# A change to a kernel

A Trainium2 kernel in raw Bass for eight cores. Each change is traced through the code before it is run; then its result is given, and at the end why.

## The inputs

From the reference program:

~~~python
D_MODEL = 1024
BATCH = 1
SEQ = 512
DEPTH = 1
N_META = 16
MLA_HEADS = 8
QK_NOPE_DIM = 128
QK_ROPE_DIM = 64
V_HEAD_DIM = 128
Q_LORA_RANK = 384
KV_LORA_RANK = 256
ROPE_THETA = 10000.0
Q_BLOCK = 128
SOFTMAX_SCALE = (QK_NOPE_DIM + QK_ROPE_DIM) ** -0.5
D_ATTN = MLA_HEADS * V_HEAD_DIM
SSM_HEADS = 16
SSM_HEAD_DIM = 64
SSM_GROUPS = 2
HEADS_PER_GROUP = SSM_HEADS // SSM_GROUPS
SSM_STATE = 128
SSM_CONV = 4
CHUNK = 128
D_SSM = SSM_HEADS * SSM_HEAD_DIM
D_XBC = D_SSM + 2 * SSM_GROUPS * SSM_STATE
D_MIX = D_ATTN + D_SSM
D_FF = 2816
FFN_CONV = 3
EPS = 1e-6
IN_SPLITS = (Q_LORA_RANK, KV_LORA_RANK, QK_ROPE_DIM, D_SSM, D_XBC, SSM_HEADS)
D_IN = sum(IN_SPLITS)
kernel_name = 'hymba_mla_ssd_convffn_layer'
_drawn_inputs = setup_inputs
def setup_inputs(seed: int = 0) -> dict:
    key = jax.random.key(seed)
    ks = jax.random.split(key, 26)
    f32 = jnp.float32
    def nrm(k, shape, scale):
        return scale * jax.random.normal(k, shape, f32)
    def gain(k, n):
        return 1.0 + 0.05 * jax.random.normal(k, (DEPTH, n), f32)
    dt0 = jnp.exp(jax.random.uniform(ks[17], (DEPTH, SSM_HEADS), f32, math.log(1e-3), math.log(1e-1)))
    return {
        'x': nrm(ks[0], (BATCH, SEQ, D_MODEL), 1.0),
        'meta_tokens': nrm(ks[1], (N_META, D_MODEL), 1.0),
        'norm_mix_pre': gain(ks[2], D_MODEL),
        'norm_mix_post': gain(ks[3], D_MODEL),
        'norm_ffn_pre': gain(ks[4], D_MODEL),
        'norm_ffn_post': gain(ks[5], D_MODEL),
        'w_in': nrm(ks[6], (DEPTH, D_MODEL, D_IN), D_MODEL ** -0.5),
        'q_a_norm': gain(ks[7], Q_LORA_RANK),
        'w_uq': nrm(ks[8], (DEPTH, Q_LORA_RANK, MLA_HEADS, QK_NOPE_DIM + QK_ROPE_DIM), Q_LORA_RANK ** -0.5),
        'kv_a_norm': gain(ks[9], KV_LORA_RANK),
        'w_ukv': nrm(ks[10], (DEPTH, KV_LORA_RANK, MLA_HEADS, QK_NOPE_DIM + V_HEAD_DIM), KV_LORA_RANK ** -0.5),
        'attn_out_norm': gain(ks[11], D_ATTN),
        'ssm_conv_w': nrm(ks[12], (DEPTH, SSM_CONV, D_XBC), SSM_CONV ** -0.5),
        'ssm_conv_b': nrm(ks[13], (DEPTH, D_XBC), 0.02),
        'ssm_dt_bias': dt0 + jnp.log(-jnp.expm1(-dt0)),
        'ssm_A_log': jnp.log(jax.random.uniform(ks[14], (DEPTH, SSM_HEADS), f32, 1.0, 16.0)),
        'ssm_D': 1.0 + 0.1 * jax.random.normal(ks[15], (DEPTH, SSM_HEADS), f32),
        'ssm_norm': gain(ks[16], D_SSM),
        'w_out': nrm(ks[18], (DEPTH, D_MIX, D_MODEL), D_MIX ** -0.5),
        'w_up': nrm(ks[19], (DEPTH, D_MODEL, 2 * D_FF), D_MODEL ** -0.5),
        'ffn_conv_w': nrm(ks[20], (DEPTH, FFN_CONV, 2 * D_FF), FFN_CONV ** -0.5),
        'ffn_conv_b': nrm(ks[21], (DEPTH, 2 * D_FF), 0.02),
        'w_down': nrm(ks[22], (DEPTH, D_FF, D_MODEL), D_FF ** -0.5),
    }
def setup_inputs(seed=0):
    import zlib
    import numpy as np
    out = dict(_drawn_inputs(seed))
    spreads = {}
    factors = {'ssm_conv_b': 3.247, 'ffn_conv_b': 3.312}
    for name, (base, spread) in spreads.items():
        noise = np.random.default_rng([zlib.crc32(name.encode()), seed]).standard_normal(out[name].shape)
        drawn = base * np.exp(spread * noise) if base else spread * noise
        out[name] = __import__('jax').numpy.asarray(drawn.astype(out[name].dtype))
    for name, factor in factors.items():
        out[name] = (out[name] * factor).astype(out[name].dtype)
    return out
~~~

## The kernel

This version passes the check below. Parts that the changes do not touch are left out, as marked.

~~~python
from contextlib import ExitStack
import concourse.bass as bass
import numpy as np
from concourse import mybir
F32 = mybir.dt.float32
F32R = mybir.dt.float32r
BF16 = mybir.dt.bfloat16
ALU = mybir.AluOpType
ACT = mybir.ActivationFunctionType
AX = mybir.AxisListType
P = 128
BANK = 512
CORES = 8
D, SEQ, META = 1024, 512, 16
TOK = META + SEQ
OWN = SEQ // CORES
HALO = 2
WIN = OWN + HALO
W0 = TOK - WIN
HALF = TOK // 2
KD = D // P
HEADS, NOPE, ROPE, DV = 8, 128, 64, 128
R_Q, R_KV = 384, 256
KQ, KKV = R_Q // P, R_KV // P
SCALE = float(NOPE + ROPE) ** -0.5
SH, SP, GROUPS, STATE, TAPS = 16, 64, 2, 128, 4
D_SSM = SH * SP
XT = D_SSM // P
HG = SH // GROUPS
GC = HG * SP
CT = XT + 2 * GROUPS
PAST = 4
KEYT = PAST + 1
# ... lines 34 to 44 left out
V_QA = V_PRE + KD
V_KVA = V_QA + KQ
V_ATT = V_KVA + KKV
V_SN = V_ATT + HEADS
V_FF = V_SN + XT
V_CW = V_FF + KD
# ... lines 51 to 57 left out
STREAM = (
    [("kd", KD * 80, True), ("kv0", D, True)]
# ... lines 60 to 65 left out
    + [(f"z{k}", D, True) for k in range(KD)]
    + [(f"uv{i}", 4 * KKV * DV, False) for i in range(2)]
    + [(f"xs{m}", D, True) for m in range(XT)]
    + [(f"out{k}", D, True) for k in range(2 * KD)]
# ... lines 70 to 72 left out
AT = {name: i for i, (name, _, _) in enumerate(STREAM)}
SPLITS = [name for name, _, split in STREAM if split]
SPLIT_AT = {name: j for j, name in enumerate(SPLITS)}
SLOTS = 9
PARTS = 7
EXTRA = 8
FFN = AT["up0"]
X2_BANKS = (6, 7, 0, 1)
LEAD = 4
# ... lines 82 to 84 left out
    if i < FFN + EXTRA:
        return SLOTS + i - FFN
    turn = (i - FFN - EXTRA) % (SLOTS + EXTRA)
    return (FFN + turn) % SLOTS if turn < SLOTS else turn
def part_at(j):
# ... lines 90 to 103 stand in the diff
            return ctx.enter_context(nc.semaphore(name))
        top = [(nc.sbuf_base + 63) // 64 * 64]
        def size(shape, dt):
            n = 4 if dt != BF16 else 2
# ... lines 108 to 118 left out
        ident = fixed("ident", [P, P])
        ident_bf = fixed("ident_bf", [P, P], BF16)
        ones = fixed("ones", [P, P])
        after = fixed("after", [P, P])
        upto = fixed("upto", [WIN, WIN])
# ... lines 124 to 127 left out
        skip_b = fixed("skip_b", [WIN, SH])
# ... lines 129 to 132 left out
        smt = fixed("ssm_cols", [P, KEYT, 48])
        dtm = fixed("dt_past", [P, 2, PAST, SH])
        w_st = fixed("state_weights", [P, PAST, SH])
        acs = fixed("acs", [WIN, 2, SH])
        exp_a = fixed("exp_a", [SH, 1])
        rstd_kv = fixed("rstd_kv", [P, TOK])
        o_x = top[0]
        xhi = fixed("x_hi", [P, KD, TOK], F32R)
        xlo = fixed("x_lo", [P, KD, TOK], F32R)
        o_x_end = top[0]
        whi = [fixed(f"weights_hi_{i}", [P, D], F32R) for i in range(PARTS)]
# ... lines 144 to 159 left out
        x32 = at("x32", [P, KD, TOK], 0)
        sqk = [at(f"x_square_{k}", [P, TOK], 8 + k) for k in range(KD)]
        sqsum = at("x_square_sum", [P, TOK], 16)
        kvr = at("kv_raw", [P, KKV, TOK], 0)
        kvsq = at("kv_square", [P, KKV, TOK], 2)
# ... lines 165 to 173 left out
        dt_a = at("dt_a", [SH, TOK], 10)
        dt_b = at("dt_b", [SH, TOK], 11)
        probs_t = at("probs_t", [P, KEYT, ROWS], 0, F32R)
        probs = [at(f"probs_{i}", [RW, TOK], 5 + i) for i in range(2)]
        o_lat = at("o_lat", [P, KKV, ROWS], 23)
        probs_lo = at("probs_lo", [P, PAST, ROWS], 8, F32R)
        kv_hi = at("kv_hi", [P, KKV, TOK], 18, F32R)
        kv_lo = at("kv_lo", [P, KKV, TOK], 12, F32R)
        qlat_hi = at("q_lat_hi", [P, KKV, ROWS], 20, F32R)
        qlat_lo = at("q_lat_lo", [P, KKV, ROWS], 23, F32R)
        kv_tok_lo = at("kv_tok_lo", [P, KEYT, R_KV], 14, F32R)
        o_n = at("o_rows_normed", [WIN, HEADS * DV], 9)
        kv_t = at("kv_t", [P, KKV, TOK], 12)
# ... lines 187 to 193 left out
        qlat = at("q_lat_t", [P, KKV, ROWS], 23)
        mask32 = at("score_mask_32", [WIN, TOK], 23)
        attn_hi = at("attn_hi", [P, HEADS, WIN], 0, F32R)
        attn_lo = at("attn_lo", [P, HEADS, WIN], 1, F32R)
        attn_t = at("attn_t", [P, HEADS, WIN], 2)
        acs_mov = at("acs_moving", [WIN, SH, WIN], 0)
        dec = at("decay", [WIN, SH, WIN], 26)
        skip_d = at("skip_diagonal", [WIN, SH, WIN], 16)
# ... lines 202 to 216 left out
        x2t = late("x2_t", [P, KD, WIN])
# ... lines 218 to 234 left out
        ps = ctx.enter_context(nc.psum_tensor("ps", [P, 8, BANK], F32))
        s_x = [sem(f"x_landed_{k}") for k in range(KD)]
        s_vec, s_tab, s_xw, s_gain, s_h1_own, s_out = (
            sem(n) for n in ("vectors_landed", "tables_landed", "x_window_landed", "gains_landed", "h1_own_landed",
# ... lines 239 to 245 stand in the diff
        s_xhi, s_xhia, s_xlo, s_sq, s_sqadd = (
            sem(n) for n in ("x_hi", "x_hi_scalar", "x_lo", "x_squared", "x_squares_added"))
        s_ss, s_rstd, s_rt, s_rtc = sem("x_square_sums"), sem("rstd"), sem("rstd_turned"), sem("rstd_t")
        s_evac = sem("tile_copied")
        s_dtx, s_dtl, s_dt, s_dtt, s_smt = (
            sem(n) for n in ("dt_biased", "dt_log", "dt_ready", "dt_turned", "dt_cols"))
# ... lines 252 to 258 stand in the diff
        s_qrc, s_qpe, s_qturn, s_uqc = (
            sem(n) for n in ("q_rows_copied", "q_pe_rotated", "q_heads_turned", "q_heads_copied"))
        s_crow, s_cturn = sem("c_rows_copied"), sem("c_turned")
        s_qlc, s_qlhi, s_qllo = sem("q_lat_copied"), sem("q_lat_hi"), sem("q_lat_lo")
        s_kvhi, s_kvlo, s_kthi, s_ktlo = sem("kv_hi"), sem("kv_lo"), sem("kv_tok_hi"), sem("kv_tok_lo")
        s_plo = sem("probs_lo")
        s_S, s_max, s_exp, s_P, s_T, s_pt = (
            sem(n) for n in ("scores_ready", "max_ready", "exps_ready", "probs_ready", "probs_turned", "probs_t"))
        s_ztanh, s_zs = sem("z_tanh"), sem("z_silu")
        s_ol, s_olc = sem("o_lat_done"), sem("o_lat_copied")
        s_on, s_aturn, s_at, s_ahi, s_alo = (
            sem(n) for n in ("o_rows_normed", "o_turned", "attn_t", "attn_hi", "attn_lo"))
        s_conv, s_tanh, s_silu = sem("conv_done"), sem("conv_tanh"), sem("silu_ready")
        s_bturn, s_btok = sem("b_turned"), sem("b_tok_ready")
        s_xturn, s_xw_tok, s_xdte, s_st = (
            sem(n) for n in ("xs_turned", "xs_tok_copied", "xs_weighted", "state_done"))
        s_stc = sem("state_copied")
        s_amov, s_seg, s_dect, s_decx, s_dec2, s_skipd, s_cb, s_M = (
            sem(n) for n in ("acs_moving", "segments", "segments_subtracted", "decays", "decays_times_dt",
                             "skip_diagonal", "cb_ready", "mix_ready"))
        s_ydiag, s_yo, s_yg, s_yn, s_yt, s_ytc, s_shi, s_slo = (
            sem(n) for n in ("y_diag", "y_off_scaled", "y_gated", "y_normed", "y_turned",
                             "ssm_t", "ssm_hi", "ssm_lo"))
        s_mix, s_mixsq, s_mixb, s_ysq2, s_yb = (
            sem(n) for n in ("mix_half_done", "mix_squared", "mix_bias", "y_half_squared", "y_bias"))
        s_rpost, s_h1, s_h1sq, s_h1sum, s_rff, s_diag, s_h1t, s_x2 = (
            sem(n) for n in ("rstd_post", "h1_ready", "h1_squared", "h1_squares_added", "rstd_ffn", "rstd_ffn_diagonal",
                             "h1_turned", "x2_t"))
        s_fconv, s_fth, s_actf = (sem(n) for n in ("ffn_conv", "ffn_tanh", "act_ready"))
        s_vtap = sem("value_tap")
        s_rlast, s_y, s_ygain = sem("rstd_last"), sem("y_out_ready"), sem("y_half_by_gain")
        def slot_of(name):
            return slot_at(AT[name]), len(before(slot_at, AT[name]))
# ... lines 292 to 294 left out
        def used(name):
            return s_used, AT[name] + 1
        def block_of(name):
            return ring[slot_of(name)[0]][:, 0:STREAM[AT[name]][1]]
        def lower_of(name):
            return wlo[slot_of(name)[0]][:, 0:STREAM[AT[name]][1]]
        def pair(b, r=P, w=HALF):
# ... lines 302 to 308 left out
        WHOLE = ((0, HALF), (HALF, TOK))
        TILES = [("kd", 80, WHOLE), ("kv0", P, WHOLE), ("kv1", P, WHOLE), ("B0", P, WHOLE), ("B1", P, WHOLE),
                 ("C0", P, ((TOK - CWIN, TOK),)), ("C1", P, ((TOK - CWIN, TOK),))] + \
                [(f"xs{m}", P, WHOLE) for m in range(XT)]
        TILE = {name: n for n, (name, _, _) in enumerate(TILES)}
        CONVS = ["B0", "B1", "C0", "C1"] + [f"xs{m}" for m in range(XT)]
        CONV_CH = {"B0": XT, "B1": XT + 1, "C0": XT + 2, "C1": XT + 3} | {f"xs{m}": m for m in range(XT)}
# ... lines 316 to 321 left out
        def _(sp):
            def load(i):
                name, n, _ = STREAM[i]
# ... lines 325 to 331 left out
            for k in range(1, KD):
# ... lines 333 to 338 left out
            sp.dma_start(skip_b[:, :], skip.broadcast_to([WIN, SH])).then_inc(s_tab, 16)
            for i in range(2, AT["xs0"]):
                load(i)
            sp.dma_start(xw[:, :], x_win).then_inc(s_xw, 16)
            for i in range(AT["xs0"], AT["out2"]):
                load(i)
            sp.wait_ge(s_alo, 1)
            for e in (0, 1, 5, 6):
                load(AT[f"up{e}"])
            for i in range(AT["out2"], AT["out4"]):
                load(i)
            sp.wait_ge(s_M, 1)
            load(AT["up2"])
            for i in range(AT["out4"], AT["out8"]):
                load(i)
            sp.wait_ge(s_alo, 1)
            sp.dma_start(gain_b[:, :, :], gains.unsqueeze(0).broadcast_to([P, 2, D])).then_inc(s_gain, 16)
            for i in range(AT["out8"], AT["up0"]):
                load(i)
            sp.wait_ge(s_ydiag, GROUPS)
            load(AT["up4"])
            load(AT["up7"])
            sp.wait_ge(s_yn, GROUPS)
            load(AT["up3"])
            for i in range(AT["up8"], len(STREAM)):
# ... lines 364 to 370 left out
        def _(pool):
            n = [0]
            def step(ins):
                ins.then_inc(s_pool, 1)
# ... lines 375 to 398 stand in the diff
            for t in (ident, ident_bf):
                step(pool.affine_select(out=t[:, :], in_=t[:, :], compare_op=ALU.not_equal, fill=1.0, base=0,
                                        pattern=[[-1, P]], channel_multiplier=1))
            step(pool.affine_select(out=after[:, :], in_=after[:, :], compare_op=ALU.is_gt, fill=0.0, base=0,
                                    pattern=[[-1, P]], channel_multiplier=1))
            step(pool.affine_select(out=upto[:, :], in_=upto[:, :], compare_op=ALU.is_ge, fill=0.0, base=0,
# ... lines 405 to 409 left out
            for b in range(2):
                step(pool.tensor_copy(swap[:, b * H2:(b + 1) * H2], ident[0:ROPE, (1 - b) * H2:(2 - b) * H2]))
            step(pool.tensor_copy(pick_bf[:, :].rearrange("p (h q) -> p h q", q=WIN),
                                  ident_bf[0:WIN, 0:WIN].unsqueeze(1).broadcast_to([WIN, HEADS, WIN])))
            pool.wait_ge(s_vec, 16)
            step(pool.tensor_scalar(vech[:, :], vec[:, V_CW:V_CW + (TAPS + 1) * CT], 0.5, None, ALU.mult))
            step(pool.tensor_scalar(vecf[:, 0:FTAPS, :], vec[:, V_FW:V_FW + FTAPS * CF]
                                    .rearrange("p (w c) -> p w c", w=FTAPS)[:, :, 0:KF], 0.5, None, ALU.mult))
            step(pool.tensor_scalar(vecf[:, FTAPS, :], vec[:, V_FB:V_FB + KF], 0.5, None, ALU.mult))
# ... lines 419 to 453 stand in the diff
            n = [0]
            def step(ins):
                ins.then_inc(s_act, 1)
                n[0] += 1
            def done():
                act.wait_ge(s_act, n[0])
            made = [0]
            def upper_upto(last, lead=LEAD):
                while made[0] <= ahead(last, lead):
                    j = made[0]
                    made[0] += 1
                    w = STREAM[AT[SPLITS[j]]][1]
                    act.wait_ge(*landed(SPLITS[j]))
                    if before(part_at, j):
                        act.wait_ge(s_used, AT[SPLITS[before(part_at, j)[-1]]] + 1)
                    sc.activation(whi[part_at(j)][:, 0:w], block_of(SPLITS[j]), ACT.Copy).then_inc(s_hi, 1)
# ... lines 470 to 477 left out
            def rstd_of_parts(dst, last, bias, bias_ready, squared, signal):
                act.wait_ge(*bias_ready)
                act.wait_ge(*squared)
                step(sc.activation(dst, last, ACT.Ln, scale=1.0 / D, bias=bias))
# ... lines 482 to 485 left out
            for k in range(KD):
                act.wait_ge(s_x[k], 16)
                if k % 2:
                    sc.activation(xhi[:, k, :], x32[:, k, :], ACT.Copy, scale=vec[:, V_PRE + k:V_PRE + k + 1])\
                        .then_inc(s_xhia, 1)
                sc.activation(sqk[k][:, :], x32[:, k, :], ACT.Square).then_inc(s_sq, 1)
# ... lines 492 to 499 left out
            step(sc.activation(rstd_t[:, 0:1], ps[0:WIN, 6, 0:1], ACT.Copy))
            sc.activation(rstd_t[:, 1:2], ps[0:WIN, 6, 0:1], ACT.Copy, scale=0.5).then_inc(s_rtc, 1)
# ... lines 502 to 506 left out
            step(sc.activation(exp_a[:, :], vec[0:SH, V_AL:V_AL + 1], ACT.Exp))
            sc.activation(dt_b[:, :], dt_b[:, :], ACT.Ln, bias=1.0).then_inc(s_dtl, 1)
            upper_upto(SPLIT_AT["q1"])
            act.wait_ge(s_evac, TILE["kv0"] + 1)
            sc.activation(kvsq[:, 0, :], kvr[:, 0, :], ACT.Square).then_inc(s_kvsq, 1)
            upper_upto(SPLIT_AT["q3"])
            act.wait_ge(*used("q3"))
            done()
            step(sc.activation(q_tm[:, :], ps[0:WIN, 7, 0:R_Q], ACT.Copy, scale=rstd_t[:, 0:1]))
# ... lines 516 to 520 left out
            sc.activation(q_n[:, :], q_tm[:, :], ACT.Copy, scale=col(ST_RQ, WIN)).then_inc(s_qn, 1)
            act.wait_ge(s_evac, TILE["kv1"] + 1)
            sc.activation(kvsq[:, 1, :], kvr[:, 1, :], ACT.Square).then_inc(s_kvsq, 1)
            upper_upto(SPLIT_AT["C0"])
# ... lines 525 to 527 left out
            step(sc.activation(smt[:, 0:PAST, :], ps[:, 6, 0:PAST * 48].rearrange("p (t c) -> p t c", c=48), ACT.Copy))
            sc.activation(smt[0:WIN, PAST, :], ps[0:WIN, 6, PAST * 48:KEYT * 48], ACT.Copy).then_inc(s_smt, 1)
            act.wait_ge(s_qt, 1)
            for k in range(KQ):
                ins = sc.activation(q_nt[:, k, :], ps[:, 7, k * WIN:(k + 1) * WIN], ACT.Copy,
# ... lines 533 to 535 left out
            sc.activation(w_st[:, :, :], ps[:, 6, 0:PAST * SH].rearrange("p (t h) -> p t h", h=SH), ACT.Exp)\
                .then_inc(s_wexp, 1)
            step(sc.activation(acs[:, 0, :], ps[0:WIN, 6, PAST * SH:KEYT * SH], ACT.Copy))
            sc.activation(acs[:, 1, :], ps[0:WIN, 6, PAST * SH:KEYT * SH], ACT.Exp).then_inc(s_wexp, 1)
# ... lines 540 to 547 left out
            upper_upto(SPLIT_AT["C1"])
            act.wait_ge(*used("C1"))
            act.wait_ge(s_qn, 1)
            sc.activation(c_rows[:, :], ps[0:CWIN, 2, 0:GROUPS * STATE], ACT.Copy).then_inc(s_crow, 1)
            act.wait_ge(s_kvturn, 1)
            step(sc.activation(kv_tok[:, 0:2, :], ps[:, 4, :].rearrange("p (t c) -> p t c", c=R_KV), ACT.Copy))
# ... lines 554 to 559 stand in the diff
                act.wait_ge(*used(f"uq{2 * b + 2}"))
                sc.activation(q_rows[:, b * BANK:(b + 1) * BANK], ps[0:WIN, 4 + b, :], ACT.Copy).then_inc(s_qrc, 1)
                if b == 0:
                    upper_upto(SPLIT_AT["z2"], 0)
            act.wait_ge(s_qturn, 1)
            sc.activation(two(qpe[:, :]), pair(3, ROPE), ACT.Copy).then_inc(s_uqc, 1)
            for b in range(2):
                act.wait_ge(s_qturn, b + 2)
                sc.activation(qnope[:, b * HALF:(b + 1) * HALF], ps[:, 4 + b, 0:HALF], ACT.Copy).then_inc(s_uqc, 1)
            tanh_of("C0", WIN)
            tanh_of("C1", WIN)
            upper_upto(SPLIT_AT["z3"], 0)
            act.wait_ge(*used("uk1"))
            sc.activation(two(qlat[:, 1, :]), pair(3), ACT.Copy).then_inc(s_qlc, 1)
            act.wait_ge(s_qlc, KKV)
            for ct in range(KKV):
                sc.activation(qlat_hi[:, ct, :], qlat[:, ct, :], ACT.Copy).then_inc(s_qlhi, 1)
            act.wait_ge(s_dect, 1)
            sc.activation(dec[:, :, :], dec[:, :, :], ACT.Exp).then_inc(s_decx, 1)
            def turned(r):
                act.wait_ge(s_T, r + 1)
                w = rows(r)
                step(sc.activation(probs_t[:, 0:PAST, RW * r:RW * r + w],
                                   ps[:, 4, 0:PAST * w].rearrange("p (t q) -> p t q", q=w), ACT.Copy))
                sc.activation(probs_t[0:TOK - PAST * P, PAST, RW * r:RW * r + w], ps[0:TOK - PAST * P, 5, 0:w],
                              ACT.Copy).then_inc(s_pt, 1)
            for r in range(RT + 1):
# ... lines 587 to 595 left out
                if r < RT:
                    upper_upto(SPLIT_AT["z0"] + min(7, 2 * r + 3))
                if r == 1:
                    act.wait_ge(s_kvtok, 1)
                    sc.activation(kv_tok_hi[:, 0:PAST, :], kv_tok[:, 0:PAST, :], ACT.Copy).then_inc(s_kthi, 1)
                    sc.activation(kv_tok_hi[0:TOK - PAST * P, PAST, :], kv_tok[0:TOK - PAST * P, PAST, :], ACT.Copy)\
# ... lines 602 to 606 left out
            upper_upto(SPLIT_AT["xs1"])
            for ct in range(KKV):
                for h in range(2):
                    act.wait_ge(s_ol, 2 * ct + h + 1)
                    sc.activation(o_lat[:, ct, h * HALF:(h + 1) * HALF], ps[:, 2 * ct + h, 0:HALF], ACT.Copy)\
# ... lines 612 to 618 left out
            sc.activation(two(o_n[:, :]), o_rows, ACT.Copy, scale=col(ST_OSQ + 1, WIN)).then_inc(s_on, 1)
            upper_upto(SPLIT_AT["xs2"])
            sc.preload_act_table(ACT.Tanh)
            def xs_copies(m):
                act.wait_ge(s_xturn, m + 1)
                sc.activation(xs_tok[:, m * P:(m + 1) * P], ps[0:WIN, 5, 0:P], ACT.Copy).then_inc(s_xw_tok, 1)
            def state_copy(d):
                act.wait_ge(s_st, d + 1)
                sc.activation(state[:, 2 * d * P:2 * (d + 1) * P], ps[:, 6, 0:2 * P], ACT.Copy).then_inc(s_stc, 1)
            for m in range(XT + 2):
                upper_upto(SPLIT_AT["xs0"] + m + 2 if m <= XT else SPLIT_AT["out5"])
                if m < XT:
                    tanh_of(f"xs{m}")
                if m == 0:
                    act.wait_ge(s_bturn, 1)
                    sc.activation(b_tok[:, :, 0:STATE], ps[:, 4, :].rearrange("p (t c) -> p t c", c=P), ACT.Copy)\
                        .then_inc(s_btok, 1)
                    act.wait_ge(s_bturn, 2)
                    sc.activation(b_tok[:, :, STATE:], ps[:, 5, :].rearrange("p (t c) -> p t c", c=P), ACT.Copy)\
                        .then_inc(s_btok, 1)
                if m == 1:
                    act.wait_ge(s_at, 1)
                    sc.activation(attn_hi[:, :, :], attn_t[:, :, :], ACT.Copy).then_inc(s_ahi, 1)
# ... lines 642 to 646 left out
            for g in range(GROUPS):
# ... lines 648 to 653 left out
                sc.activation(y_n[:, cols], y_tm[:, cols], ACT.Copy, scale=col(ST_Y + 2 + g, WIN)).then_inc(s_yn, 1)
                if g == 0:
                    upper_upto(SPLIT_AT["out7"])
            for g in range(GROUPS):
                act.wait_ge(s_ytc, g + 1)
                t = slice(4 * g, 4 * g + 4)
                sc.activation(ssm_hi[:, t, :], ssm_t[:, t, :], ACT.Copy).then_inc(s_shi, 1)
                upper_upto(SPLIT_AT["out9"] + g)
            upper_upto(len(SPLITS) - 1)
            done()
            for half in range(2):
                act.wait_ge(*(used(f"out{2 * KD - 1}") if half else (s_mix, 1)))
# ... lines 666 to 699 left out
        def _(dve):
# ... lines 701 to 705 left out
            def done():
                dve.wait_ge(s_dve, n[0])
            made = [0]
            def lower_upto(last, lead=LEAD):
# ... lines 710 to 725 stand in the diff
                if k % 2 == 0:
                    ve.tensor_scalar(xhi[:, k, :], x32[:, k, :], vec[:, V_PRE + k:V_PRE + k + 1], None, ALU.mult)\
                        .then_inc(s_xhi, 1)
                    dve.wait_ge(s_xhi, k // 2 + 1)
                else:
                    dve.wait_ge(s_xhia, k // 2 + 1)
                ve.scalar_tensor_tensor(xlo[:, k, :], x32[:, k, :], vec[:, V_PRE + k:V_PRE + k + 1],
# ... lines 733 to 742 stand in the diff
            ve.tensor_scalar(dt_a[:, :], dt_a[:, :], vec[0:SH, V_DTB:V_DTB + 1], None, ALU.add).then_inc(s_dtx, 1)
            lower_upto(2)
            dve.wait_ge(*used("kv0"))
            ve.tensor_tensor(two(kvr[:, 0, :]), pair(1), two(rstd_b[:, :]), ALU.mult).then_inc(s_evac, 1)
            lower_upto(SPLIT_AT["B0"], 0)
# ... lines 748 to 753 left out
            step(ve.tensor_tensor(sm[0:SH, :], dt_a[:, :], dt_b[:, :], ALU.add))
            done()
            ve.tensor_scalar(sm[32:32 + SH, :], sm[0:SH, :], exp_a[:, 0:1], -1.0, ALU.mult, ALU.mult).then_inc(s_dt, 1)
            lower_upto(SPLIT_AT["q3"])
# ... lines 758 to 762 left out
            ve.tensor_tensor(kpe_t[:, :], kpe_t[:, :], ktmp[:, :], ALU.add).then_inc(s_kpe, 1)
            lower_upto(SPLIT_AT["C0"])
            def convolve(name):
# ... lines 766 to 793 left out
                step(ve.tensor_scalar(cvt, xpad[b][:, o + TAPS - 1:o + TAPS - 1 + w], tap(TAPS - 1), tap(TAPS),
                                      ALU.mult, ALU.add))
                for t in range(TAPS - 1):
                    done()
                    ins = ve.scalar_tensor_tensor(cvt, xpad[b][:, o + t:o + t + w], tap(t), cvt, ALU.mult, ALU.add)
# ... lines 799 to 802 left out
            def silu(name):
# ... lines 804 to 807 left out
                ve.scalar_tensor_tensor(dst, tanh_c[:, 0:w], 1.0, conv[i % 2][:, 0:w], ALU.add, ALU.mult)\
# ... lines 809 to 811 left out
            for j in range(KKV):
                ve.scalar_tensor_tensor(kv_t[:, j, :], kvr[:, j, :], vec[:, V_KVA + j:V_KVA + j + 1], rstd_kv[:, :],
                                        ALU.mult, ALU.mult).then_inc(s_kvt, 1)
            dve.wait_ge(s_smt, 1)
# ... lines 816 to 821 stand in the diff
            done()
            ve.tensor_tensor(w_st[:, :, :], w_st[:, :, :], dtm[:, 0, :, :], ALU.mult).then_inc(s_wst, 1)
            silu("B1")
            lower_upto(SPLIT_AT["C1"])
            def turned_by(table, half=None):
                t = rope_q[:, table, :] if half is None else rope_q[:, table, half]
                return t.unsqueeze(1).broadcast_to([WIN, HEADS, t.shape[-1]])
# ... lines 829 to 835 left out
                                      ALU.mult))
            done()
            ve.tensor_tensor(qpe_rows[:, :], qpe_rows[:, :], qpetmp[:, :], ALU.add).then_inc(s_qpe, 1)
            convolve("C0")
# ... lines 840 to 845 stand in the diff
                dve.wait_ge(s_qlhi, ct + 1)
                ve.tensor_tensor(qlat_lo[:, ct, :], qlat[:, ct, :], qlat_hi[:, ct, :].bitcast(F32), ALU.subtract)\
                    .then_inc(s_qllo, 1)
            lower_upto(SPLIT_AT["z0"], 0)
            dve.wait_ge(s_seg, 1)
            dve.wait_ge(s_wexp, 2)
            ve.tensor_tensor(dec[:, :, :].rearrange("p (b h) l -> p b h l", b=4),
                             ps[0:WIN, 4:8, 0:4 * WIN].rearrange("p b (h l) -> p b h l", l=WIN),
                             acs[:, 0, :].rearrange("p (b h) -> p b h", b=4).unsqueeze(3)
                             .broadcast_to([WIN, 4, 4, WIN]), ALU.subtract).then_inc(s_dect, 1)
            lower_upto(SPLIT_AT["z2"], 0)
            def probs_lower(r):
# ... lines 858 to 860 left out
                ve.tensor_tensor(probs_lo[:, :, q], ps[:, 4, 0:PAST * w].rearrange("p (t q) -> p t q", q=w),
                                 probs_t[:, 0:PAST, q].bitcast(F32), ALU.subtract).then_inc(s_plo, 1)
                ve.tensor_tensor(probs_lo_end[:, q], ps[0:k, 5, 0:w], probs_t[0:k, PAST, q].bitcast(F32), ALU.subtract)\
                    .then_inc(s_plo, 1)
            for r in range(RT):
# ... lines 866 to 870 left out
                lower_upto(SPLIT_AT["z0"] + min(7, 2 * r + 2), 0)
                dve.wait_ge(s_exp, r + 1)
                step(ve.reciprocal(col(ST_RDEN + r, w), col(ST_DEN + r, w)))
                done()
                ve.tensor_scalar(probs[r % 2][0:w, :], probs[r % 2][0:w, :], col(ST_RDEN + r, w), None, ALU.mult)\
                    .then_inc(s_P, 1)
# ... lines 877 to 882 stand in the diff
                    ve.tensor_tensor(kv_tok_lo[:, 0:PAST, :], kv_tok[:, 0:PAST, :], kv_tok_hi[:, 0:PAST, :].bitcast(F32),
                                     ALU.subtract).then_inc(s_ktlo, 1)
                    ve.tensor_tensor(kv_tok_lo[0:k, PAST, :], kv_tok[0:k, PAST, :], kv_tok_hi[0:k, PAST, :].bitcast(F32),
                                     ALU.subtract).then_inc(s_ktlo, 1)
            probs_lower(RT - 1)
            dve.wait_ge(s_ztanh, 1)
            ve.scalar_tensor_tensor(zs[:, :].rearrange("p (a b) -> p a b", a=2),
                                    zs[:, :].rearrange("p (a b) -> p a b", a=2), 1.0, ps[0:WIN, 6:8, :],
                                    ALU.add, ALU.mult).then_inc(s_zs, 1)
            lower_upto(SPLIT_AT["xs1"])
            def weigh(m):
# ... lines 894 to 896 left out
                w = w_st[:, :, 2 * m:2 * m + 2].unsqueeze(3).broadcast_to([P, PAST, 2, SP])
# ... lines 898 to 901 left out
            for m in range(XT + 1):
                lower_upto(SPLIT_AT["xs0"] + m + 2)
                if m < XT:
                    convolve(f"xs{m}")
                    if m == 1:
                        gain_a = vec[:, V_ATT:V_ATT + HEADS].rearrange("p (a h) -> p a h", a=2).unsqueeze(3)
                        dve.wait_ge(s_aturn, 1)
                        ve.tensor_tensor(attn_t[:, :, :].rearrange("p (a h) q -> p a h q", a=2),
                                         pair(3).rearrange("p a (h q) -> p a h q", q=WIN),
                                         gain_a.broadcast_to([P, 2, HEADS // 2, WIN]), ALU.mult).then_inc(s_at, 1)
                    silu(f"xs{m}")
                if m:
                    weigh(m - 1)
                if m == 3:
                    dve.wait_ge(s_cb, 1)
                    dve.wait_ge(s_dec2, 1)
                    ve.tensor_tensor(dec[:, :, :].rearrange("p (g h) l -> p g h l", g=GROUPS),
# ... lines 919 to 924 stand in the diff
                dve.wait_ge(s_ydiag, g + 1)
                ve.tensor_tensor(heads(y_tm[:, cols]), heads(ps[0:WIN, 7, :]),
                                 acs[:, 1, g * HG:(g + 1) * HG].unsqueeze(2).broadcast_to([WIN, HG, SP]), ALU.mult)\
                    .then_inc(s_yo, 1)
                dve.wait_ge(s_yo, g + 1)
                step(ve.tensor_tensor(y_tm[:, cols], ps[0:WIN, g, :], y_tm[:, cols], ALU.add))
# ... lines 931 to 934 left out
            lower_upto(SPLIT_AT["out7"])
            for g in range(GROUPS):
                t = slice(4 * g, 4 * g + 4)
                dve.wait_ge(s_yt, g + 1)
                ve.tensor_tensor(ssm_t[:, t, :], ps[:, 4 + g, 0:4 * WIN].rearrange("p (t q) -> p t q", q=WIN),
                                 vec[:, V_SN + 4 * g:V_SN + 4 * g + 4].unsqueeze(2).broadcast_to([P, 4, WIN]), ALU.mult)\
                    .then_inc(s_ytc, 1)
                dve.wait_ge(s_shi, g + 1)
                ve.tensor_tensor(ssm_lo[:, t, :], ssm_t[:, t, :], ssm_hi[:, t, :].bitcast(F32), ALU.subtract)\
                    .then_inc(s_slo, 1)
                lower_upto(SPLIT_AT["out9"] + g)
            lower_upto(len(SPLITS) - 1)
# ... lines 947 to 956 left out
            def residual(q):
                cols = slice(q * D // 4, (q + 1) * D // 4)
                ve.scalar_tensor_tensor(h1[:, cols], mix_n[:, cols], col(ST_TAIL + 3, WIN), xw[:, cols], ALU.mult,
                                        ALU.add).then_inc(s_h1, 1)
            def ffn_in(q):
                dve.wait_ge(s_h1t, q + 1)
                ve.tensor_tensor(x2t[:, 2 * q:2 * q + 2, :],
                                 ps[:, X2_BANKS[q], 0:2 * WIN].rearrange("p (t q) -> p t q", q=WIN),
                                 vec[:, V_FF + 2 * q:V_FF + 2 * q + 2].unsqueeze(2).broadcast_to([P, 2, WIN]),
# ... lines 966 to 969 left out
            ve.tensor_reduce(col(ST_TAIL + 8, WIN), stat[0:WIN, ST_TAIL + 4:ST_TAIL + 8], AX.X, ALU.add).then_inc(s_h1sum, 1)
            dve.wait_ge(s_rff, 1)
            ve.tensor_scalar(rstd_diag[:, :], ident[0:WIN, 0:WIN], col(ST_TAIL + 9, WIN), None, ALU.mult).then_inc(s_diag, 1)
            for q in range(4):
                ffn_in(q)
            def ffn_chunk(b):
# ... lines 976 to 979 left out
                for t in (2, 1, 0):
                    for i in (0, 1, 3) if t == 2 else range(4):
# ... lines 982 to 990 left out
                        if t == 2:
                            ins = ve.tensor_scalar(dst[:, i, :], x, w, bias, ALU.mult, ALU.add)
                        else:
                            ins = ve.scalar_tensor_tensor(dst[:, i, :], x, w, dst[:, i, :], ALU.mult, ALU.add)
# ... lines 995 to 1000 left out
            def gate(b):
# ... lines 1002 to 1004 left out
                step(ve.scalar_tensor_tensor(out, th[b % 2][:, :, :], 1.0, dst[:, 0:2, :], ALU.add, ALU.mult))
# ... lines 1006 to 1019 left out
            for half in range(2):
                cols = slice(half * BANK, (half + 1) * BANK)
                ve.scalar_tensor_tensor(y_out[:, cols], y_out[:, cols], col(ST_LAST + 4, OWN), h1_own[:, cols], ALU.mult,
                                        ALU.add).then_inc(s_y, 1)
        @block.tensor
        def _(pe):
# ... lines 1026 to 1032 stand in the diff
            def tile(name, follow_x=False):
                n = TILE[name]
                _, m, halves = TILES[n]
                hi, lo = split_ready(name)
                for k in range(KD):
                    if follow_x:
                        pe.wait_ge(s_xlo, k + 1)
                    for h, (c0, c1) in enumerate(halves):
                        out = ps[0:m, 2 * (n % 2) + h, 0:c1 - c0]
                        w = slice(k * m, (k + 1) * m)
                        mm(out, hi[:, w], xhi[:, k, c0:c1], start=k == 0, stop=False)
                        mm(out, hi[:, w], xlo[:, k, c0:c1], start=False, stop=False)
                        ins = mm(out, lo[:, w], xhi[:, k, c0:c1], start=False, stop=k == KD - 1)
                ins.then_inc(s_used, 1)
            def rows_by(outs, x_hi, x_lo, hi, lo, cols, first, last):
                for out, w in zip(outs, cols):
                    mm(out, x_hi, hi[:, w], start=first, stop=False)
                    mm(out, x_lo, hi[:, w], start=False, stop=False)
                    ins = mm(out, x_hi, lo[:, w], start=False, stop=last)
# ... lines 1052 to 1057 left out
            pe.wait_ge(s_sqadd, KD - 1)
            for h, (c0, c1) in enumerate(WHOLE):
                ins = mm(ps[:, 4 + h, 0:HALF], ones[:, :], sqsum[:, c0:c1], start=True, stop=True)
            ins.then_inc(s_ss, 1)
            for i in range(4):
                hi, lo = split_ready(f"q{i}")
                for kk in range(2):
                    k = 2 * i + kk
                    ins = rows_by([ps[0:WIN, 7, 0:R_Q]], xhi[:, k, win], xlo[:, k, win], hi, lo,
                                  [slice(kk * R_Q, (kk + 1) * R_Q)], k == 0, k == KD - 1)
                ins.then_inc(s_used, 1)
            pe.wait_ge(s_rstd, 1)
            mm(ps[0:WIN, 6, 0:1], rstd_b[0:1, win], ones[0:1, 0:1], start=True, stop=True).then_inc(s_rt, 1)
            pe.wait_ge(s_evac, 1)
            tile("kv1")
            pe.wait_ge(s_const, 1)
            for h, (c0, c1) in enumerate(WHOLE):
                ins = mm(ps[0:ROPE, 4 + h, 0:HALF], swap[:, :], kraw[:, c0:c1], start=True, stop=True)
# ... lines 1076 to 1085 stand in the diff
            for t in range(PAST):
                turn(ps[:, 6, t * 48:(t + 1) * 48], sm[:, t * P:(t + 1) * P], 48)
            turn(ps[0:WIN, 6, PAST * 48:KEYT * 48], sm[:, win], 48).then_inc(s_dtt, 1)
            pe.wait_ge(s_qn, 1)
            for k in range(KQ):
# ... lines 1091 to 1095 left out
            for i in range(2):
                hi, lo = split_ready(f"C{i}")
                for kk in range(4):
                    k = 4 * i + kk
                    ins = rows_by([ps[0:CWIN, 2, 0:GROUPS * STATE]], xhi[:, k, TOK - CWIN:TOK], xlo[:, k, TOK - CWIN:TOK],
                                  hi, lo, [slice(kk * GROUPS * STATE, (kk + 1) * GROUPS * STATE)], k == 0, k == KD - 1)
                ins.then_inc(s_used, 1)
            pe.wait_ge(s_dtm, 1)
            for t in range(PAST):
                out = ps[:, 6, t * SH:(t + 1) * SH]
                for u in range(t, PAST):
                    mm(out, (after if u == t else ones)[:, :], dtm[:, 1, u, :], start=u == t, stop=u == PAST - 1)
            mm(ps[0:WIN, 6, PAST * SH:KEYT * SH], upto[:, :], smt[0:WIN, PAST, 32:48], start=True, stop=True)\
                .then_inc(s_suf, 1)
            pe.wait_ge(s_kvt, KKV)
            pe.wait_ge(s_wexp, 2)
            for t in range(KEYT):
                w = key_rows(t)
                for j in range(KKV):
                    c = (t % 2) * R_KV + j * P
                    ins = turn(ps[0:w, 4 + t // 2, c:c + P], kv_t[:, j, t * P:t * P + w], P)
            ins.then_inc(s_kvturn, 1)
            pe.wait_ge(s_qnt, KQ)
            chunk = 0
            for i in range(5):
# ... lines 1121 to 1129 left out
                for c in range(min(2, 9 - chunk)):
                    bank, k = (7, 4, 5)[chunk // KQ], chunk % KQ
                    ins = mm(ps[0:WIN, bank, :], q_nt[:, k, :], block_of(f"uq{i}")[:, c * BANK:(c + 1) * BANK],
# ... lines 1133 to 1146 left out
            for i in range(2):
                pe.wait_ge(s_uqc, i + 2)
                pe.wait_ge(*landed(f"uk{i}"))
                w = block_of(f"uk{i}")
                for hh in range(4):
                    h = 4 * i + hh
                    for ct in range(KKV):
                        ins = mm(ps[:, 4 + 2 * ct + i, hh * WIN:(hh + 1) * WIN],
# ... lines 1155 to 1157 left out
            pe.wait_ge(s_qlc, KKV)
            pe.wait_ge(s_amov, 1)
            for b in range(4):
                mm(ps[0:WIN, 4 + b, 0:4 * WIN], ones[0:WIN, 0:WIN], acs_mov[:, 4 * b:4 * b + 4, :], start=True, stop=False)
                ins = mm(ps[0:WIN, 4 + b, 0:4 * WIN], ident_bf[0:WIN, 0:WIN],
                         later_bf[:, :].unsqueeze(1).broadcast_to([WIN, 4, WIN]), start=False, stop=True)
            ins.then_inc(s_seg, 1)
            def scores(r):
                q = slice(RW * r, RW * r + rows(r))
                for h, (c0, c1) in enumerate(WHOLE):
                    out = ps[0:rows(r), 2 * ((r + 1) % 2) + h, 0:HALF]
                    for ct in range(KKV):
                        mm(out, qlat_hi[:, ct, q], kv_hi[:, ct, c0:c1], start=ct == 0, stop=False)
# ... lines 1171 to 1182 left out
            def z_rows(k):
                hi, lo = split_ready(f"z{k}")
                rows_by([ps[0:WIN, 6, :], ps[0:WIN, 7, :]], xhi[:, k, win], xlo[:, k, win], hi, lo, HALVES, k == 0,
                        k == KD - 1).then_inc(s_used, 1)
            pe.wait_ge(s_kvlo, 1)
            pe.wait_ge(s_qllo, KKV)
# ... lines 1189 to 1221 left out
            for i in range(2):
                pe.wait_ge(s_olc, 2 * KKV - 1 + i)
# ... lines 1224 to 1232 left out
            def turn_values(m):
                pe.wait_ge(s_silu, CONVS.index(f"xs{m}") + 1)
# ... lines 1235 to 1255 left out
            def y_rows(g):
                pe.wait_ge(s_stc, (g + 1) * (XT // 2 // GROUPS))
                pe.wait_ge(s_M, 1)
# ... lines 1259 to 1273 left out
            for m in range(XT + 2):
                if m < XT:
                    if m < 2:
                        pe.wait_ge(s_olc, 2 * KKV)
                    else:
                        pe.wait_ge(s_evac, TILE[f"xs{m}"] - 1)
                    tile(f"xs{m}")
                elif m == XT:
                    pe.wait_ge(s_alo, 1)
                    pe.wait_ge(s_evac, TILE["xs6"] + 1)
# ... lines 1284 to 1315 left out
            for k in range(KD, 2 * KD - 2):
                if k % 4 == 0:
                    pe.wait_ge(s_slo, (k - KD) // 4 + 1)
# ... lines 1319 to 1427 left out
    for core in range(CORES):
# ... lines 1429 to 1455 left out
~~~

## The check

Each version is built for the chip and then run in the instruction-level simulator with its race detector on. The run must end, and the outputs must be finite and agree with the reference within bounds. A version can fail by a data race, a semaphore race, a deadlock, NaN or inf, wrong values, a read of memory that it has not written, or a refusal by the build. The simulator fills memory that was never written with NaN and refuses most reads of bytes that still belong to an earlier tile.

## Change 1, to the kernel above

~~~diff
--- before.py
+++ after.py
@@ -90,14 +90,9 @@
     return j % PARTS
 def before(place, i):
     return [b for b in range(i) if place(b) == place(i)]
-def on_pool(j):
-    name = SPLITS[j]
-    return name.startswith("xs") or (j > SPLIT_AT["z0"] and (j % 3 == 2 if name[0] in "zo" else j % 2 == 1))
 def ahead(last, lead):
     last = min(last, len(SPLITS) - 1)
     return max(j for j in range(len(SPLITS)) if j <= last or AT[SPLITS[j]] <= AT[SPLITS[last]] + lead)
-def lower_count(j):
-    return sum(on_pool(i) == on_pool(j) for i in range(j + 1))
 def layer(nc, x_t, x_win, weights, vectors, skip, gains, cos, sin, rope_win, score_mask, y_t):
     with ExitStack() as ctx:
         def sem(name):
@@ -239,7 +234,7 @@
                              "out_written"))
         s_land = [sem(f"block_landed_{i}") for i in range(SLOTS + EXTRA)]
         s_used = sem("block_multiplied")
-        s_hi, s_lov, s_lop = sem("upper_ready"), sem("lower_ready_vector"), sem("lower_ready_pool")
+        s_hi, s_lo = sem("upper_ready"), sem("lower_ready")
         s_act, s_dve, s_pool = sem("scalar_steps"), sem("vector_steps"), sem("pool_steps")
         s_const = sem("constants_ready")
         s_ones = sem("ones_ready")
@@ -252,7 +247,6 @@
         s_dtm, s_suf, s_wexp, s_wst = sem("dt_masked"), sem("decay_sums"), sem("decay_exps"), sem("state_weights")
         s_kswap, s_kpe = sem("k_pe_swapped"), sem("k_pe_ready")
         s_decm = sem("decays_times_cb")
-        s_kvsum = sem("kv_squares_added")
         s_kvsq, s_kvss, s_rkv, s_kvt, s_kvturn, s_kvtok = (
             sem(n) for n in ("kv_squared", "kv_sums", "rstd_kv", "kv_t_ready", "kv_turned", "kv_tok_ready"))
         s_qn, s_qt, s_qnt = sem("q_normed"), sem("q_turned"), sem("q_t_ready")
@@ -375,24 +369,8 @@
                 n[0] += 1
             def done():
                 pool.wait_ge(s_pool, n[0])
-            made = [0]
-            def lower_upto(last, lead=LEAD):
-                while made[0] <= ahead(last, lead):
-                    j = made[0]
-                    made[0] += 1
-                    if on_pool(j):
-                        w = STREAM[AT[SPLITS[j]]][1]
-                        pool.wait_ge(s_hi, j + 1)
-                        pool.tensor_tensor(lower_of(SPLITS[j]), block_of(SPLITS[j]),
-                                           whi[part_at(j)][:, 0:w].bitcast(F32), ALU.subtract).then_inc(s_lop, 1)
             pool.memset(ones[:, :], 1.0).then_inc(s_ones, 1)
             pool.memset(col(ST_EPS), EPS).then_inc(s_ones, 1)
-            for k in range(1, KD):
-                pool.wait_ge(s_sq, k + 1)
-                if k > 1:
-                    pool.wait_ge(s_sqadd, k - 1)
-                pool.tensor_tensor(sqsum[:, :], sqk[0][:, :] if k == 1 else sqsum[:, :], sqk[k][:, :],
-                                   ALU.add).then_inc(s_sqadd, 1)
             for t in (ident, ident_bf, after, upto, later_bf, sm, xpad[0], xpad[1]):
                 step(pool.memset(t[:, :], 1.0 if t in (after, upto) else 0.0))
             done()
@@ -419,35 +397,6 @@
             pool.wait_ge(s_tab, 16 * 5)
             done()
             pool.tensor_copy(mask_bf[:, :], mask32[:, :]).then_inc(s_const, 1)
-            def over_l(ap):
-                return ap.unsqueeze(2).broadcast_to([WIN, SH, WIN])
-            def over_h(ap):
-                return ap.unsqueeze(1).broadcast_to([WIN, SH, WIN])
-            pool.wait_ge(s_kvsq, KKV)
-            pool.tensor_tensor(kvsq[:, 0, :], kvsq[:, 0, :], kvsq[:, 1, :], ALU.add).then_inc(s_kvsum, 1)
-            pool.wait_ge(s_smt, 1)
-            pool.wait_ge(s_kvt, KKV)
-            pool.tensor_tensor(acs_mov[:, :, :], over_h(upto[:, :]), over_l(smt[0:WIN, PAST, 32:48]), ALU.mult)\
-                .then_inc(s_amov, 1)
-            pool.wait_ge(s_kpe, 1)
-            pool.tensor_copy(kv_hi[:, :, :], kv_t[:, :, :]).then_inc(s_kvhi, 1)
-            pool.wait_ge(s_kvhi, 1)
-            pool.wait_ge(s_kvturn, 1)
-            pool.tensor_tensor(kv_lo[:, :, :], kv_t[:, :, :], kv_hi[:, :, :].bitcast(F32), ALU.subtract).then_inc(s_kvlo, 1)
-            pool.wait_ge(s_decx, 1)
-            pool.tensor_tensor(dec[:, :, :], dec[:, :, :], over_l(smt[0:WIN, PAST, 0:SH]), ALU.mult)\
-                .then_inc(s_dec2, 1)
-            lower_upto(SPLIT_AT["xs3"], 0)
-            pool.wait_ge(s_ahi, 1)
-            pool.tensor_tensor(attn_lo[:, :, :], attn_t[:, :, :], attn_hi[:, :, :].bitcast(F32), ALU.subtract)\
-                .then_inc(s_alo, 1)
-            pool.tensor_tensor(skip_d[:, :, :], over_h(ident[0:WIN, 0:WIN]), over_l(skip_b[:, :]), ALU.mult)\
-                .then_inc(s_skipd, 1)
-            lower_upto(SPLIT_AT["xs6"], 0)
-            pool.wait_ge(s_skipd, 1)
-            pool.wait_ge(s_decm, 1)
-            pool.tensor_tensor(dec[:, :, :], dec[:, :, :], skip_d[:, :, :], ALU.add).then_inc(s_M, 1)
-            lower_upto(len(SPLITS) - 1)
         @block.scalar
         def _(act):
             sc = nc.scalar
@@ -554,6 +503,9 @@
             step(sc.activation(kv_tok[:, 2:4, :], ps[:, 5, :].rearrange("p (t c) -> p t c", c=R_KV), ACT.Copy))
             sc.activation(kv_tok[0:TOK - PAST * P, 4, :], ps[0:TOK - PAST * P, 6, 0:R_KV], ACT.Copy)\
                 .then_inc(s_kvtok, 1)
+            act.wait_ge(s_kvt, KKV)
+            act.wait_ge(s_kpe, 1)
+            sc.activation(kv_hi[:, :, :], kv_t[:, :, :], ACT.Copy).then_inc(s_kvhi, 1)
             upper_upto(SPLIT_AT["z1"], 0)
             tanh_of("B1")
             for b in range(2):
@@ -710,16 +662,19 @@
                 while made[0] <= ahead(last, lead):
                     j = made[0]
                     made[0] += 1
-                    if not on_pool(j):
-                        w = STREAM[AT[SPLITS[j]]][1]
-                        dve.wait_ge(s_hi, j + 1)
-                        ve.tensor_tensor(lower_of(SPLITS[j]), block_of(SPLITS[j]),
-                                         whi[part_at(j)][:, 0:w].bitcast(F32), ALU.subtract).then_inc(s_lov, 1)
+                    w = STREAM[AT[SPLITS[j]]][1]
+                    dve.wait_ge(s_hi, j + 1)
+                    ve.tensor_tensor(lower_of(SPLITS[j]), block_of(SPLITS[j]),
+                                     whi[part_at(j)][:, 0:w].bitcast(F32), ALU.subtract).then_inc(s_lo, 1)
             def bias_of(dst, src, squared, signal):
                 dve.wait_ge(squared, 1)
                 ve.tensor_scalar(dst, src, 1.0 / D, EPS, ALU.mult, ALU.add).then_inc(signal, 1)
             def heads(ap, e=SP):
                 return ap.rearrange("p (h e) -> p h e", e=e)
+            def over_l(ap):
+                return ap.unsqueeze(2).broadcast_to([WIN, SH, WIN])
+            def over_h(ap):
+                return ap.unsqueeze(1).broadcast_to([WIN, SH, WIN])
             dve.wait_ge(s_vec, 16)
             for k in range(KD):
                 dve.wait_ge(s_x[k], 16)
@@ -733,10 +688,15 @@
                                         xhi[:, k, :].bitcast(F32), ALU.mult, ALU.subtract).then_inc(s_xlo, 1)
                 if k == 0:
                     lower_upto(0, 0)
+                else:
+                    dve.wait_ge(s_sq, k + 1)
+                    if k > 1:
+                        dve.wait_ge(s_sqadd, k - 1)
+                    ve.tensor_tensor(sqsum[:, :], sqk[0][:, :] if k == 1 else sqsum[:, :], sqk[k][:, :], ALU.add)\
+                        .then_inc(s_sqadd, 1)
             lower_upto(1)
             dve.wait_ge(s_rstd, 1)
             dve.wait_ge(*used("kd"))
-            dve.wait_ge(s_sqadd, KD - 1)
             step(ve.tensor_tensor(two(dt_a[:, :]), ps[ROPE:80, 0:2, 0:HALF], two(rstd_b[ROPE:80, :]), ALU.mult))
             ve.tensor_tensor(two(kraw[:, :]), pair(0, ROPE), two(rstd_b[0:ROPE, :]), ALU.mult).then_inc(s_evac, 1)
             done()
@@ -816,6 +776,8 @@
             valid = vec[:, V_VALID:V_VALID + PAST].unsqueeze(2).broadcast_to([P, PAST, SH])
             step(ve.tensor_tensor(dtm[:, 0, :, :], smt[:, 0:PAST, 0:SH], valid, ALU.mult))
             ve.tensor_tensor(dtm[:, 1, :, :], smt[:, 0:PAST, 32:48], valid, ALU.mult).then_inc(s_dtm, 1)
+            ve.tensor_tensor(acs_mov[:, :, :], over_h(upto[:, :]), over_l(smt[0:WIN, PAST, 32:48]), ALU.mult)\
+                .then_inc(s_amov, 1)
             silu("B0")
             convolve("B1")
             dve.wait_ge(s_wexp, 1)
@@ -840,6 +802,9 @@
             silu("C0")
             convolve("C1")
             silu("C1")
+            dve.wait_ge(s_kvhi, 1)
+            dve.wait_ge(s_kvturn, 1)
+            ve.tensor_tensor(kv_lo[:, :, :], kv_t[:, :, :], kv_hi[:, :, :].bitcast(F32), ALU.subtract).then_inc(s_kvlo, 1)
             dve.wait_ge(*used("uk1"))
             ve.tensor_copy(two(qlat[:, 0, :]), pair(2)).then_inc(s_qlc, 1)
             for ct in range(KKV):
@@ -877,6 +842,9 @@
                 if r:
                     probs_lower(r - 1)
                 lower_upto(SPLIT_AT["z0"] + min(7, 2 * r + 3), 2)
+                if r == 0:
+                    dve.wait_ge(s_decx, 1)
+                    ve.tensor_tensor(dec[:, :, :], dec[:, :, :], over_l(smt[0:WIN, PAST, 0:SH]), ALU.mult).then_inc(s_dec2, 1)
                 if r == 1:
                     dve.wait_ge(s_kthi, 2)
                     k = TOK - PAST * P
@@ -919,6 +887,16 @@
                                      dec[:, :, :].rearrange("p (g h) l -> p g h l", g=GROUPS),
                                      ps[0:WIN, 7, 0:GROUPS * WIN].rearrange("p (g l) -> p g l", l=WIN).unsqueeze(2)
                                      .broadcast_to([WIN, GROUPS, HG, WIN]), ALU.mult).then_inc(s_decm, 1)
+                if m == 2:
+                    dve.wait_ge(s_ahi, 1)
+                    ve.tensor_tensor(attn_lo[:, :, :], attn_t[:, :, :], attn_hi[:, :, :].bitcast(F32), ALU.subtract)\
+                        .then_inc(s_alo, 1)
+                    ve.tensor_tensor(skip_d[:, :, :], over_h(ident[0:WIN, 0:WIN]), over_l(skip_b[:, :]), ALU.mult)\
+                        .then_inc(s_skipd, 1)
+                if m == 4:
+                    dve.wait_ge(s_skipd, 1)
+                    dve.wait_ge(s_decm, 1)
+                    ve.tensor_tensor(dec[:, :, :], dec[:, :, :], skip_d[:, :, :], ALU.add).then_inc(s_M, 1)
             for g in range(GROUPS):
                 lower_upto(SPLIT_AT["out3"] + 2 * g)
                 cols = slice(g * GC, (g + 1) * GC)
@@ -1026,7 +1004,7 @@
             mm = nc.tensor.matmul
             def split_ready(name):
                 j = SPLIT_AT[name]
-                pe.wait_ge(s_lop if on_pool(j) else s_lov, lower_count(j))
+                pe.wait_ge(s_lo, j + 1)
                 return whi[part_at(j)], lower_of(name)
             def turn(out_ap, in_ap, k):
                 return nc.tensor.transpose(out_ap, in_ap, ident[0:k, 0:k])
@@ -1076,10 +1054,11 @@
             ins.then_inc(s_kswap, 1)
             pe.wait_ge(s_evac, 2)
             tile("B0")
-            pe.wait_ge(s_kvsum, 1)
+            pe.wait_ge(s_kvsq, KKV)
             pe.wait_ge(s_kpe, 1)
             for h, (c0, c1) in enumerate(WHOLE):
-                ins = mm(ps[:, 4 + h, 0:HALF], ones[:, :], kvsq[:, 0, c0:c1], start=True, stop=True)
+                for j in range(KKV):
+                    ins = mm(ps[:, 4 + h, 0:HALF], ones[:, :], kvsq[:, j, c0:c1], start=j == 0, stop=j == KKV - 1)
             ins.then_inc(s_kvss, 1)
             pe.wait_ge(s_dt, 1)
             pe.wait_ge(s_rtc, 1)
~~~

### Trace

1. Hunks in order.
 - Helpers `on_pool` and `lower_count` go. `s_lov`/`s_lop` become `s_lo`; `s_kvsum` goes.
 - Pool loses: lower parts, `sqsum` adds, kvsq add, `acs_mov`, `kv_hi`, `kv_lo`, `dec` multiply, `attn_lo`, `skip_d`, final `dec` add.
 - ScalarE gains `kv_hi` after `s_kvtok`.
 - VectorE gains every lower part, the `sqsum` adds, `acs_mov`, `kv_lo`, `dec` multiply at r == 0, `attn_lo`/`skip_d` at m == 2, `dec` add at m == 4. It loses one wait on `s_sqadd`.
 - PE waits on `s_lo` at j + 1, and sums the two kvsq rows in banks 4 and 5.

2. Lower counting. VectorE walks `made[0]` from 0 upward and increments `s_lo` once per j, so `pe.wait_ge(s_lo, j + 1)` means parts 0..j are complete. One engine increments it. The part `whi[j % 7]` is rewritten by ScalarE only after `s_used` of its last user, and that matmul waited for the lower part. Closed.

3. `sqsum`. k=1 waits `s_sq` >= 2 and writes `sqk[0]+sqk[1]`; k=2 waits `s_sq` >= 3 and `s_sqadd` >= 1; k=7 waits 8 and 6, and leaves `s_sqadd` at 7. PE waits for `KD - 1` = 7. ScalarE's printed squares wait only on `s_x`, so they do not wait for VectorE. At k=0 VectorE already waited for `s_hi` >= 1 in the old code.

4. Does the removed `dve.wait_ge(s_sqadd, KD - 1)` expose `dt_a`? `dt_a` is at slot 10, where `sqk[2]` lies. The adds are now earlier instructions of VectorE itself. `s_rstd` is awaited, and the rstd value rests on `s_ss`, which PE raises after `s_sqadd` 7. The path covers all reads.

5. kvsq. PE waits `s_kvsq` >= 2, so both rows are squared. Per half, j=0 has start and j=1 has stop, in bank 4 then bank 5: one group per bank. `s_kpe` still guards the earlier swap result in those banks. ScalarE's second square waits for `s_evac` 3, which VectorE gives for kv1 without needing `s_kvss`.

6. `acs_mov`: [66, 16, 66] fp32 is 4224 bytes, slots 0 and 1, exactly where `kvr` lies. The old code waited `s_kvt`. Who may still read `kvr`? VectorE's own `kv_t` instructions precede it; the Trainium skill's "VectorE: DVE Perf Modes" says the next op does not start until the pipe is empty, which protects a write after a read (its warning concerns reads after writes). ScalarE's squares of `kvr` precede its `s_smt` increment, which VectorE awaits. `smt` is likewise covered. `upto` comes from Pool: PE waits `s_const` before the swap that raises `s_kswap`; VectorE's wait on that is in lines left out, but its kpe work must consume the swapped result. No gap is printed.

7. `kv_hi` at slots 18 and 19. ScalarE waits `s_kvt` 2 and `s_kpe` 1, and has itself produced `smt`; this covers every former Pool wait. `kv_lo` at slot 12 overwrites `kv_t` in place: VectorE waits `s_kvhi` (ScalarE has read) and `s_kvturn` (PE has read). The read of `kv_t`, VectorE's own write, is ordered through `s_kvt` to ScalarE and back. Can it cycle? ScalarE's copy comes before its C0 and C1 tanh, and needs PE's `s_kvturn`, which needs `s_kvt` and `s_wexp` 2, both raised earlier. No cycle.

8. `dec`. ScalarE's exp awaits `s_dect` and precedes its r loop. VectorE at r == 0 waits `s_decx`, multiplies, and raises `s_dec2`; at m == 3 it waits for that, so the same-engine read after write is guarded. At m == 4 it waits `s_decm` and `s_skipd`. Closed by semaphores at each link.

9. Do the z lower parts block VectorE? With 11 split blocks before z0 as named (the list is partly left out), z3 is 14 and z6 is 17, newly on VectorE. r=0 first asks for z2, which is already made, and ScalarE has made uppers to z3. After probs it reaches z3 + 2 = z5; ScalarE, after its exp, goes to z7 with lead 4. r=1 reaches z7, which VectorE already made before the change. VectorE has made PE's z3 before waiting for scores(1) or the turn of row 0.

10. xs lower parts. Before the m loop: xs1 + 4 = xs5. m=0: xs6, whose part was z7's. m=1: xs7, whose part was xs0's; PE's `tile("xs0")` waits only `s_olc` 4 and a lower part already made. m=2: out0; m=3: out1; m=4: out2; m=5: out3; m=6: out4; ScalarE's `upper_upto` has the same bounds.

11. Here the loader matters: out2 and out3 are behind `sp.wait_ge(s_alo, 1)`, out4 behind `sp.wait_ge(s_M, 1)`, and both now come from VectorE. Does VectorE ask for a block before it raises the gate? `s_alo` is raised at the end of m=2, and out2 is first needed at m=4. `s_M` is raised at the end of m=4, and out4 is first needed at m=6. `s_alo` itself needs `s_ahi`, from ScalarE at m=1 after `s_at`, which VectorE raises at m=1. ScalarE reaches out2 at m=4, too. Every gate opens first, two trips ahead.

12. `s_M` needs `s_cb` at m=3, an existing wait. Its PE side is in lines left out, but the new add waits for nothing further from PE.

13. `skip_d` at slot 16 overlaps the end of `kv_tok_lo` (5120 bytes from slot 14, ending in slot 16). PE's o_lat reads precede `s_ol`, the o rows, `s_aturn`, `s_at` and `s_ahi`, which VectorE awaits. `ident` and `skip_b` are old Pool or loader data; PE's `s_const` wait follows Pool's `s_tab` 80 if the mask copy is its only raiser.

14. The tail. y at g=0 goes to out7 and g=1 to out9, blocks VectorE already lowered. `lower_upto(out7)` adds out11, whose upper needs out4 used; ScalarE already demands that before its yn(1), and out4's lower part was made at m=6. out14 needs out7 used, lowered at g=0. No new cycle.

15. Legality. New vector operands are SBUF tensors starting at partition 0, so the quadrant hang in the Trainium skill's "VectorE: DVE Perf Modes" does not arise. `over_l`/`over_h` are defined in the vector block before use. The F32R outputs match existing forms.

16. Weighing. The riskiest new point is the loader gate cycle; it is closed by raising `s_M` at m == 4, before out4 is requested at m == 6. The riskiest new access is `acs_mov` over `kvr`, closed by queue order and `dve.wait_ge(s_smt, 1)`. The left-out lines leave a small doubt. The forecast is a pass.

Verdict before the run: it passes the check (chance of passing: 88 in 100).

### Result

The version failed with a data race.

~~~text
RaceCondition: Single-core race (core 0)
WRITE(acs_moving_140) without proper synchronization with prior op READ(kv_raw_103) which is DVE instruction #47, but this WRITE is only synchronized with DVE instructions through #45.
Prior Instruction I-1033 : DVE TensorScalarPtr wait:S[rstd_kv]>=1 out=[dt.float32@kv_t_127_set:[[1056, 128], [1, 528]]] in=[dt.float32@kv_raw_103_set:[[1056, 128], [1, 528]], dt.float32@vec_49_set+11:[[279, 128], [1, 1]], dt.float32@rstd_kv_71_set:[[528, 128], [1, 528]]] op0=AluOpType.mult reverse0=False op1=AluOpType.mult reverse1=False apply_transpose=False is_tensor_scalar_addr=False is_scalar_tensor_tensor=True is_tensor_tensor_scan=False negate_second_output=False  update:S[kv_t_ready]++1
Current Instruction I-1038 : DVE TensorTensor out=[dt.float32@acs_moving_140_set:[[1056, 66], [1, 1056]]] in=[dt.float32@upto_56_set:[[66, 66], [0, 16], [1, 66]], dt.float32@ssm_cols_66_set+224:[[240, 66], [1, 16], [0, 66]]] op=AluOpType.mult  update:S[acs_moving]++1
~~~

## Trying a fix

The message sets the `acs_mov` write, I-1038, against I-1033, DVE instruction #47: the second `kv_t` instruction, still reading `kvr[:, 1, :]`. `acs_mov` has 16 * 66 * 4 = 4224 bytes per partition from slot 0, exactly the two 2112-byte rows of `kvr`. The write is ordered only behind DVE #45, so neither `kv_t` instruction is covered. Step 6 relied on queue order, and `s_smt` comes from ScalarE without following `s_kvt`. Pool had waited for `s_kvt` at `KKV`; the move to VectorE dropped that wait. A repair can supply it. Directly before `acs_mov` it covers both reads and leaves the `dtm` instructions unheld. The other moved instructions keep their semaphore chains: `s_sqadd`, `s_kvhi`, `s_decx`, `s_ahi`, `s_skipd` and `s_decm`.

~~~diff
--- before.py
+++ after.py
@@ -777,4 +777,5 @@
             step(ve.tensor_tensor(dtm[:, 0, :, :], smt[:, 0:PAST, 0:SH], valid, ALU.mult))
             ve.tensor_tensor(dtm[:, 1, :, :], smt[:, 0:PAST, 32:48], valid, ALU.mult).then_inc(s_dtm, 1)
+            dve.wait_ge(s_kvt, KKV)
             ve.tensor_tensor(acs_mov[:, :, :], over_h(upto[:, :]), over_l(smt[0:WIN, PAST, 32:48]), ALU.mult)\
                 .then_inc(s_amov, 1)
~~~

Both `kv_t` instructions raise `s_kvt`, and both stand earlier in VectorE's queue, so a wait for 2 orders their reads before the write and cannot form a cycle. No count and no space changes. What remains is a second fault hidden by the first, likely at an overlap or loader gate resting on left-out lines. The printed chains for `kv_lo`, `dec`, `attn_lo` and `skip_d` look closed, so a pass is expected. Chance of passing: 87 in 100.

The patched version passed the check.

The pass confirms that a wait on `s_kvt` clears the race and that no further fault shows in the check; the patched version was not run on a chip. The patch cures the fault and undoes none of the change; it gives up only the overlap across that wait. The try misread one thing: the `in=[dt.float32@kv_raw_103_set:` operand has no offset, so I-1033 is the first `kv_t` instruction, not the second.

## Why change 1 failed

The deciding rule comes from the message: the detector does not accept order on VectorE's queue as completion, even for a write after a read. Before the change, Pool's own wait for the readers' increments protected the reuse.

On a chip the harm is unlikely (not run). The VectorE page describes a DRAIN that normally delays the next op, and three VectorE instructions lie between the first reader and the write. That page adds that an op can start earlier when not held, and its measurements concern reads after writes, so it does not fully settle this case.

The trace in hindsight. The forecast was wrong at step 6. It found the right overlap and the right readers, then closed with "VectorE's own `kv_t` instructions precede it" and the pipe flush. It also cited the DRAIN sentence without a later one in the same paragraph, which says that an op not held starts earlier.

The printed code argued against this: `dve.wait_ge(s_yo, g + 1)` waits on VectorE's own increment. That guards a read after a write, but the old Pool line `pool.wait_ge(s_kvt, KKV)` guarded exactly this reuse, and no wait replaced it. Step 16 named the right access and closed it with the same queue order plus `s_smt`, which by the message did not cover the readers.

Step 4 handled the like case properly, through a semaphore chain: `s_sqadd` and `s_ss` to `s_rstd`. Step 14 is false in a detail that did not decide the run: it says that VectorE already lowered the blocks up to out9. Counting from step 9's z0 at 11, out8 has index 35, and 35 % 3 == 2 made it Pool's. The patched version keeps the multiply on VectorE and restores the wait that Pool had.

To carry over. When work moves onto the engine that last read a reused buffer, check that a semaphore wait covers those reads before the overwrite: this race detector does not take VectorE's queue order as completion.
